# A change to a kernel

A Trainium2 kernel in Tile. Each change is traced through the code before it is run; then its result is given, and at the end why.

## The inputs

From the reference program:

~~~python
D_MODEL = 1024
BATCH = 1
SEQ = 1024
DEPTH = 2
GRID_W = 64
CTX_LEN = 256
Q_BLOCK = 128
ROPE_THETA = 10000.0
EPS = 1e-6
N_MOD = 6
MLA_HEADS = 8
MLA_NOPE = 64
MLA_ROPE = 32
MLA_V = 64
MLA_Q_RANK = 384
MLA_KV_RANK = 256
POOL_WINDOWS = (2, 4, 8, 16)
POOL_WIDTH = 512
POOL_GROUP = POOL_WIDTH // len(POOL_WINDOWS)
MIX0_IN = MLA_Q_RANK + MLA_KV_RANK + MLA_ROPE + POOL_WIDTH
MIX0_OUT = MLA_HEADS * MLA_V + POOL_WIDTH
GQA_HEADS = 8
GQA_KV_HEADS = 2
GQA_HEAD_DIM = 128
GQA_GROUP = GQA_HEADS // GQA_KV_HEADS
GQA_Q_W = GQA_HEADS * GQA_HEAD_DIM
GQA_KV_W = GQA_KV_HEADS * GQA_HEAD_DIM
D_FF = 2816
CONV_W = 3
N_EVEN = (DEPTH + 1) // 2
N_ODD = DEPTH // 2
kernel_name = 'hybrid_mla_pool_gqa_convffn_dit'
_drawn_inputs = setup_inputs
def setup_inputs(seed: int = 0) -> dict:
    key = jax.random.key(seed)
    ks = iter(jax.random.split(key, 32))
    D = D_MODEL
    def normal(shape, scale=1.0):
        return jax.random.normal(next(ks), shape, jnp.float32) * scale
    def gain(shape):
        return 1.0 + 0.05 * normal(shape)
    return {
        'x': normal((BATCH, SEQ, D)),
        'c': normal((BATCH, D)),
        'ctx': normal((BATCH, CTX_LEN, D)),
        'c_ctx': normal((D,)),
        'w_mod': normal((DEPTH, D, N_MOD * D), D ** -0.5),
        'b_mod': normal((DEPTH, N_MOD * D), 0.02),
        'mix0_w_in': normal((N_EVEN, D, MIX0_IN), D ** -0.5),
        'mla_g_q': gain((N_EVEN, MLA_Q_RANK)),
        'mla_w_uq': normal((N_EVEN, MLA_Q_RANK, MLA_HEADS * (MLA_NOPE + MLA_ROPE)), MLA_Q_RANK ** -0.5),
        'mla_g_kv': gain((N_EVEN, MLA_KV_RANK)),
        'mla_w_uk': normal((N_EVEN, MLA_KV_RANK, MLA_HEADS * MLA_NOPE), MLA_KV_RANK ** -0.5),
        'mla_w_uv': normal((N_EVEN, MLA_KV_RANK, MLA_HEADS * MLA_V), MLA_KV_RANK ** -0.5),
        'pool_w': normal((N_EVEN, len(POOL_WINDOWS), POOL_GROUP, POOL_GROUP), POOL_GROUP ** -0.5),
        'pool_scale': gain((N_EVEN, POOL_WIDTH)),
        'mix0_w_out': normal((N_EVEN, MIX0_OUT, D), MIX0_OUT ** -0.5),
        'gqa_w_in': normal((N_ODD, D, GQA_Q_W + 2 * GQA_KV_W), D ** -0.5),
        'gqa_g_q': gain((N_ODD, GQA_HEAD_DIM)),
        'gqa_g_k': gain((N_ODD, GQA_HEAD_DIM)),
        'gqa_w_out': normal((N_ODD, GQA_Q_W, D), GQA_Q_W ** -0.5),
        'ffn_w_up': normal((DEPTH, D, 2 * D_FF), D ** -0.5),
        'ffn_conv_w': normal((DEPTH, CONV_W, D_FF), CONV_W ** -0.5),
        'ffn_conv_b': normal((DEPTH, D_FF), 0.02),
        'ffn_w_down': normal((DEPTH, D_FF, D), D_FF ** -0.5),
        'g_final': gain((D,)),
    }
def setup_inputs(seed=0):
    import zlib
    import numpy as np
    out = dict(_drawn_inputs(seed))
    spreads = {}
    factors = {'ctx': 3.414,
     'mla_g_q': 8.0,
     'mla_g_kv': 5.288,
     'gqa_g_q': 8.0,
     'gqa_g_k': 8.0,
     'ffn_conv_b': 5.111}
    for name, (base, spread) in spreads.items():
        noise = np.random.default_rng([zlib.crc32(name.encode()), seed]).standard_normal(out[name].shape)
        drawn = base * np.exp(spread * noise) if base else spread * noise
        out[name] = __import__('jax').numpy.asarray(drawn.astype(out[name].dtype))
    for name, factor in factors.items():
        out[name] = (out[name] * factor).astype(out[name].dtype)
    return out
~~~

## The kernel

This version passes the check below. Parts that the changes do not touch are left out, as marked.

~~~python
import numpy as np
import concourse.bass as bass
import concourse.tile as tile
from concourse import mybir
F32 = mybir.dt.float32
F32R = mybir.dt.float32r
BF16 = mybir.dt.bfloat16
AF = mybir.ActivationFunctionType
ALU = mybir.AluOpType
AX = mybir.AxisListType
PSUM = bass.MemoryType.PSUM
D = 1024
# ... lines 13 to 20 left out
LAG = 2
LATE = 2
NV = 5
ENGINES = {mybir.EngineType.PE, mybir.EngineType.DVE, mybir.EngineType.Activation, mybir.EngineType.Pool}
CH = {0: (0, 512), 1: (512, 512), 2: (1024, 256)}
KV, Q = (4, 5), (6, 7, 8)
PADL, PADC, PADW = 8, 8 + 1024 + 8, 1024 + 256 + 24
GQ, GKV, PSC, G1Q, G1K, GFIN, NCOL = 0, 3, 5, 9, 10, 11, 19
def f32(ap):
    return ap.bitcast(F32)
def backbone(tc, a):
    nc = tc.nc
    V, S, P, PE, dma = nc.vector, nc.scalar, nc.gpsimd, nc.tensor, nc.sync
    live = []
    def pool(name, bufs, side, space=None):
        kw = {} if space is None else {"space": space}
        if space is None:
            kw["side"] = side
        cm = tc.tile_pool(name=name, bufs=bufs, reuse_waits="tile", **kw)
        p = cm.__enter__()
        live.append(cm)
        def close():
            live.remove(cm)
            cm.__exit__(None, None, None)
        return p, close
    def mm3(out, pairs, first=True, last=True):
        n = 3 * len(pairs)
        i = 0
        for (wh, wl), (xh, xl) in pairs:
            for w, x in ((wh, xh), (wh, xl), (wl, xh)):
                PE.matmul(out, w, x, start=first and i == 0, stop=last and i == n - 1)
                i += 1
    cpool, _ = pool("const", 1, "left")
    ident = cpool.tile([128, 128], F32, name="ident")
    cols = cpool.tile([128, NCOL], F32, name="cols")
    bmod = cpool.tile([128, 2, 48], F32, name="bmod")
    convw = cpool.tile([128, 2, 4, NF], F32, name="convw")
    ones = cpool.tile([128, 128], F32R, name="ones")
    sel = cpool.tile([128, 240], F32R, name="sel")
    epst = cpool.tile([128, 1], F32, name="epst")
    mods = [cpool.tile([128, 48, 2], F32, name=f"mod{l}") for l in (0, 1)]
    mod = {(l, w): mods[l][:, :, w] for l in (0, 1) for w in (0, 1)}
    V.memset(f32(ones), 1.0)
    V.memset(f32(sel), 0.0)
    V.memset(f32(sel[:, 112:128]), 1.0)
    V.memset(epst, EPS)
    wpool, _ = pool("w", 1, "left")
    def wload(src, n=1024, p=None, tag="w", bufs=2, halves=True):
        p = p or wpool
        raw = wpool.tile([128, 1024], F32, name="raw", tag="raw", bufs=2)
        dma.dma_start(raw[:, :n], src)
        def split(act=False, later=False):
            hi, lo = [p.tile([128, 1024], F32R, name=f"w{z}", tag=tag + z if halves else tag, bufs=bufs) for z in "hl"]
            def low(eng=V):
                eng.tensor_sub(lo[:, :n], raw[:, :n], f32(hi[:, :n]))
                return hi, lo
            if act:
                S.copy(hi[:, :n], raw[:, :n])
            else:
                P.tensor_scalar(out=hi[:, :n], in0=raw[:, :n], scalar1=1.0, scalar2=0.0, op0=ALU.mult, op1=ALU.add)
            return low if later else low()
        return split
    def wsplit(src, n=1024, **kw):
        return wload(src, n, **kw)()
    def wk(w, k, m0=0, m1=128):
# ... lines 86 to 96 stand in the diff
    def newton(v, ss, n, width, tmp, dst):
        S.activation(v, ss, AF.Identity, scale=1.0 / width, bias=epst[:, 0:1])
        ln = tmp("y", n)
        S.activation(ln, v, AF.Ln)
        S.activation(dst, ln, AF.Exp, scale=-0.5)
        def rest():
            V.tensor_mul(ln, dst, dst)
            V.scalar_tensor_tensor(out=v, in0=ln, scalar=-0.5, in1=v, op0=ALU.mult, op1=ALU.mult)
            V.scalar_tensor_tensor(out=dst, in0=v, scalar=1.5, in1=dst, op0=ALU.add, op1=ALU.mult)
        return rest
    def add_squares(xs, n, tmp, eng=None, acc=None):
        for j, x in enumerate(xs):
            if acc is None:
                acc = tmp("x", n)
                S.activation(acc, x, AF.Square)
            else:
                sq = tmp("y", n)
                S.activation(sq, x, AF.Square)
                (eng or (V if j >= len(xs) - 2 else P)).tensor_add(acc, acc, sq)
        return acc
    def squares(xs, n, tmp, eng=None, acc=None):
        acc = add_squares(xs, n, tmp, eng, acc)
        hi, lo = tmp.pair(n)
        S.copy(hi, acc)
        V.tensor_sub(lo, acc, f32(hi))
        return acc, hi, lo
    def total(sq, n, psb):
        _, hi, lo = sq
        bank = psb("ss")[:, :n]
        PE.matmul(bank, ones, hi, start=True, stop=False)
        PE.matmul(bank, ones, lo, start=False, stop=True)
        return bank
    def rms_of(sq, n, width, tmp, psb, dst):
        newton(sq[0], total(sq, n, psb), n, width, tmp, dst)()
    def rms(xs, n, width, tmp, psb, dst):
        rms_of(squares(xs, n, tmp), n, width, tmp, psb, dst)
    def norm(xs, n, tmp, psb):
        r = tmp("r", n)
        rms(xs, n, D, tmp, psb, r)
        return r
    def modulate(xs, r, n, m, first, tmp, dsts):
        for k, (x, dst) in enumerate(zip(xs, dsts)):
            for f in modulate1(k, x, r, n, m, first, tmp, dst):
                f()
    def modulate1(k, x, r, n, m, first, tmp, dst, pool=True):
        even = k % 2 == 0 or not pool
        hi, lo = dst
        sh = m[:, first * 8 + k : first * 8 + k + 1]
        sc = m[:, first * 8 + 8 + k : first * 8 + 9 + k]
        t = []
        def scale():
            t.append(tmp("y" if k % 2 == 0 else "z", n))
            if even:
                V.scalar_tensor_tensor(out=t[0], in0=x, scalar=sc, in1=r, op0=ALU.mult, op1=ALU.mult)
            else:
                P.tensor_mul(t[0], x, r)
                P.tensor_scalar(out=t[0], in0=t[0], scalar1=sc, scalar2=sh, op0=ALU.mult, op1=ALU.add)
        def high():
            if even:
                S.activation(hi, t[0], AF.Identity, bias=sh)
            else:
                S.copy(hi, t[0])
        def low():
            if even:
                V.scalar_tensor_tensor(out=lo, in0=t[0], scalar=sh, in1=f32(hi), op0=ALU.add, op1=ALU.subtract)
# ... lines 162 to 175 left out
    def load_silc(tile_of):
        sil = []
        for w in (0, 1):
            sil.append(tile_of(f"silc{w}"))
# ... lines 180 to 209 left out
        if (mt, c) not in raws:
# ... lines 211 to 236 left out
    def psb(name="b"):
        return ps.tile([128, 512], F32, name=name, tag="b", bufs=8)
    xp, close_xp = pool("xin", 1, "right")
    tmp = Tmp(xp, x=2, y=2, z=2, hi=2, lo=2, r=2, mrow=1)
    xin, H = {}, {}
    win = {}
    order = [4, 5, 6, 7, 8, 9, 3, 2, 1, 0]
    def getw(i, **kw):
        if i < len(order) and order[i] not in win:
            win[order[i]] = wload(a["win0"][order[i]], **kw)
    def split(mt):
        if mt in win and callable(win[mt]):
            win[mt] = win[mt](mt not in (4, 5, 6))
    prows = {}
    def evac(mt, c, b):
# ... lines 252 to 260 left out
        elif mt < 9:
# ... lines 262 to 264 left out
    def mm_part(mt, c):
        b = psb()[:, : CH[c][1]]
        mm3(b, [(wk(win[mt], k), H[c][k]) for k in range(8)])
# ... lines 268 to 270 left out
    def load_x(c):
        c0, n = CH[c]
        xin[c] = []
        for k in range(8):
            if k % 2 == 0:
# ... lines 276 to 278 left out
                elif c == 0 or k < 4:
                    t2 = row(k // 2 % 2, name="xin")
            if c == 1 and k > 3:
                xin[c].append(hp.tile([128, 512], F32, name="xin", tag="h", bufs=40))
                dma.dma_start(xin[c][k], a["xl"][k, :, c0 : c0 + n])
                continue
# ... lines 285 to 287 left out
            xin[c].append(t)
    def load_mod(n, half):
        res = []
        for k in range(8):
            res.append(hp.tile([128, 512], F32, name="wn", tag="h", bufs=40))
            dma.dma_start(res[-1], a["wmodn"][n, half, k])
        return res
    def mod_rows(ws):
        b = psb("mod")[:2]
# ... lines 297 to 301 left out
    def mod_turn(n, half, t, one):
        b = psb("turn")
# ... lines 304 to 339 left out
    getw(0)
    getw(1)
    g01, g11 = load_mod(0, 1), load_mod(1, 1)
    sq = squares(xin[0], 512, tmp, V)
    t0 = mod_rows(g00)
    r = tmp("r", 512)
    rms_of(sq, 512, D, tmp, psb, r)
# ... lines 347 to 351 left out
    split(4)
    split(5)
    getw(2, p=xp, tag="w", bufs=1)
# ... lines 355 to 358 left out
    def parts(mts, c, ks, banks):
        for k in ks:
            for mt in mts:
                if mt not in banks:
                    banks[mt] = psb()[:, : CH[c][1]]
                mm3(banks[mt], [(wk(win[mt], k), H[c][k])], first=k == 0, last=k == 7)
# ... lines 365 to 371 left out
    split(6)
# ... lines 373 to 375 left out
    ss2 = total(sq2, 256, psb)
    r2, r1 = tmp("r", 256), tmp("r", 512)
    rest2 = newton(sq2[0], ss2, 256, D, tmp, r2)
# ... lines 379 to 385 left out
    ss1 = total(sq1, 512, psb)
    scaled(2, r2)
    rest1 = newton(sq1[0], ss1, 512, D, tmp, r1)
# ... lines 389 to 399 left out
    tp, close_tp = pool("ta", 1, "right")
    tmp = Tmp(tp, x=3, y=2, hi=2, lo=2, r=1)
    edge = tp.tile([128, 4, 16], F32, name="edge")
    dma.dma_start(edge, a["edge"])
    rt = tp.tile([128, 2, NLAT], F32, name="rt")
# ... lines 405 to 408 left out
    jobs = [(0, n, k) for n in (2, 3) for k in range(8)]
    ph = tp.tile([128, 512], F32R, name="ph")
    pl = tp.tile([128, 512], F32R, name="pl")
    class LowRank:
        def __init__(self, mts, width, gcol, c):
            self.mts, self.width, self.gcol, self.c, self.n = mts, width, gcol, c, CH[c][1]
            self.xs = [raw_of(mt, c) for mt in mts]
            self.sq = squares(self.xs, self.n, tmp, V)
        def sum(self):
            self.ss = total(self.sq, self.n, psb)
        def root(self):
            self.r = tmp("r", self.n)
            self.rest = newton(self.sq[0], self.ss, self.n, self.width, tmp, self.r)
        def apply(self):
            self.rest()
# ... lines 424 to 429 left out
    def rope_eo(e, o, c, dst, rows, keep, eng=P):
        c0, n = CH[c]
        if c < 2:
            cs, sn = rt[:rows, 0, c0 : c0 + n], rt[:rows, 1, c0 : c0 + n]
            res = []
            for x, y, op in ((e, o, ALU.subtract), (o, e, ALU.add)):
# ... lines 436 to 439 left out
                res.append(r)
        else:
            res = [e, o]
        def rest():
            ps = [[t[:rows] for t in tmp.pair(n)] for _ in res]
            for r, (hi, _) in zip(res, ps):
                S.copy(hi, r)
            for i, (r, (hi, lo)) in enumerate(zip(res, ps)):
                V.tensor_sub(lo, r, f32(hi))
                dma.dma_start(dst(i, 0), f32(hi[:keep]))
                dma.dma_start(dst(i, 1), f32(lo[:keep]))
        return rest
    class PoolOut:
# ... lines 453 to 460 left out
        def product(self, c):
            self.b[c] = psb()[:, : CH[c][1]]
            mm3(self.b[c], [(wk((ph, pl), self.g), self.x[c])])
# ... lines 464 to 472 left out
    def qk(j, bank):
        res = []
        for x, (src, k0, nk) in enumerate(((Q, 0, 3), (KV, 3, 2))):
            for c in (2, 0, 1):
# ... lines 477 to 490 left out
                res.append(piece)
        return res
    def window(mt):
        prow = prows[mt]
        wd = WINDOWS[mt]
        cur, step = prow, 1
        while step < wd:
            h0 = 1 if step == 1 else step // 2
            nxt = row(1, name="psum")
            if step == 1:
                P.tensor_add(nxt[:, 1:PADW], prow[:, 0 : PADW - 1], prow[:, 1:PADW])
                lo_, hi_ = 1, PADW
            else:
                P.tensor_add(nxt[:, lo_ + h0 : hi_ - h0], cur[:, lo_ : hi_ - 2 * h0], cur[:, lo_ + 2 * h0 : hi_])
                lo_, hi_ = lo_ + h0, hi_ - h0
            cur, step = nxt, step * 2
        def rest():
            for s0, n in ((PADL, NLAT), (PADC, NCTX)):
                V.tensor_mul(cur[:, s0 : s0 + 8], cur[:, s0 : s0 + 8], edge[:, mt, 0:8])
                V.tensor_mul(cur[:, s0 + n - 8 : s0 + n], cur[:, s0 + n - 8 : s0 + n], edge[:, mt, 8:16])
                V.scalar_tensor_tensor(
                    out=prow[:, s0 : s0 + n], in0=cur[:, s0 : s0 + n], scalar=1.0 / wd, in1=prow[:, s0 : s0 + n],
                    op0=ALU.mult, op1=ALU.subtract,
                )
        return rest
    def mod_stream(n):
        b = [psb("mod")[:2] for _ in (0, 1)]
        def step(k):
            w = wpool.tile([128, 1024], F32, name="wn", tag="raw", bufs=2)
            dma.dma_start(w, a["wmodg"][n, k])
            for h in (0, 1):
                PE.matmul(b[h], scol[:, k, :], w[:, h * 512 : h * 512 + 512], start=k == 0, stop=k == 7)
        def end():
            for h in (0, 1):
                t = tmp("y", 512)[:2]
                S.copy(t, b[h])
                mod_turn(2 + n, h, t, 0.0)
        return [lambda k=k: step(k) for k in range(8)] + [end]
    jobs = [(0, 3, k) for k in range(8)]
    loaded = []
    def bg():
        if loaded:
            loaded.pop(0)()
        if jobs:
            j = jobs.pop(0)
            wm = mod_load(*j, tp)
            loaded.append(lambda: mod_cols(*j, (0, 1), wm))
    in_order = tc.manual_schedule(engines=ENGINES)
    in_order.__enter__()
    getw(3)
    split(7)
    getw(4)
# ... lines 543 to 548 left out
    split(8)
    k1 = LowRank(KV, 256, GKV, 1)
    b = mm_part(7, 2)
    getw(5)
# ... lines 553 to 561 left out
    praw = wpool.tile([128, 1024], F32, name="raw", tag="raw", bufs=2)
    dma.dma_start(praw[:, :512], a["pw"])
    part(8, 0)
    split(9)
# ... lines 566 to 570 left out
    getw(6)
# ... lines 572 to 583 left out
    split(3)
    q2.apply()
    q1.root()
    getw(7)
# ... lines 588 to 593 left out
    def steps(n=1):
        for _ in range(n):
            stream.pop(0)()
    fs = {}
    def eo(c):
        c0, n = CH[c]
        xs = [low[mt, c] for mt in Q]
        e, o = psb()[:, :n], psb()[:, :n]
# ... lines 602 to 607 left out
    split(2)
# ... lines 609 to 627 left out
    getw(8)
# ... lines 629 to 633 left out
    split(1)
# ... lines 635 to 640 left out
    getw(9)
# ... lines 642 to 645 left out
    po[3].product(0)
    po[3].parts(1)
    po[3].product(2)
# ... lines 649 to 652 left out
    split(0)
    po[3].product(1)
# ... lines 655 to 667 left out
    po[2].product(0)
    po[2].parts(1)
    po[2].product(2)
# ... lines 671 to 675 left out
    po[2].product(1)
    evac(0, 2, b)
    wv = wload(a["wuv"])
# ... lines 679 to 693 left out
    fill = qk(0, psb)
    fill.pop(0)()
    fill.pop(0)()
    wv = wv(True)
    po[1].product(0)
    po[1].parts(1)
    po[1].product(2)
    po[1].out(0)
    fill.pop(0)()
    po[1].product(1)
# ... lines 704 to 706 left out
    fill.pop(0)()
# ... lines 708 to 710 left out
    fill.pop(0)()
    po[0].product(0)
    po[0].parts(1)
    po[0].product(2)
    po[0].out(0)
    fill.pop(0)()
    po[0].product(1)
# ... lines 718 to 725 left out
    class Attn:
# ... lines 727 to 731 left out
        def slot(self, scores=None):
# ... lines 733 to 737 left out
            if self.exps and self.exps[0][0] < self.now:
                _, n, f = self.exps.pop(0)
                f()
                if n < 512 and self.exps and self.exps[0][0] < self.now and self.exps[0][1] < 512:
                    self.exps.pop(0)[2]()
            for f in todo:
                f()
            first = self.units.pop(0)[1]() if self.units and self.units[0][0]() else None
            if len(self.late) >= LATE or (first is None and self.late):
                self.late.pop(0)()
            if first:
                self.late.append(first)
            if self.fill:
                self.fill.pop(0)()
        def flush(self):
            while self.exps or self.early or self.units or self.late:
                self.slot()
        def stage(self, qat, kh, kl, q0, lat, sc, *weigh):
# ... lines 756 to 761 left out
            for pieces in plan:
                def scores(pieces=pieces):
                    t = self.bank()
                    todo = []
                    for n, (i, kc) in enumerate(pieces):
# ... lines 767 to 772 left out
                        todo.append(lambda r=rows[i], o=o, kc=kc: r.piece(o, kc))
# ... lines 774 to 776 left out
        class Row:
# ... lines 778 to 783 left out
            def piece(self, s, kc):
                mx, n, at = self.mx, self.n, self.at
                j = len(self.parts)
                self.parts.append((s, kc))
# ... lines 788 to 792 left out
                if isinstance(self.neg, float):
# ... lines 794 to 797 left out
                for j, (s, kc) in enumerate(parts):
                    at.exps.append((at.now, s.shape[-1], lambda s=s, kc=kc, j=j: self.exp(s, kc, j)))
            def exp(self, s, kc, j):
                if self.p is None:
# ... lines 802 to 804 left out
                if j == self.n - 1:
                    self.at.early.append(self.normalise)
# ... lines 807 to 813 left out
        def weigh(self, rows, kts, pv, done):
# ... lines 815 to 818 left out
            for u in range(0, n, 2):
                def first(u=u):
# ... lines 821 to 828 left out
                    def second():
                        if u == 0:
                            out.append(self.ps.tile([128, 256], F32, name="pv", tag="pv", bufs=1))
# ... lines 832 to 840 left out
                self.units.append((ready, first))
    def vpart(t, bank):
        t0 = t % 4 * 128
        b = bank()
        mm3(b, [(tuple(x[:, t0 : t0 + 128] for x in low[KV[k], t // 4]), tuple(x[:, k * 512 : k * 512 + 512] for x in wv)) for k in range(2)])
# ... lines 846 to 851 left out
    for t in range(NV):
        vpart(t, psb)
# ... lines 854 to 857 left out
    def prob():
        ring.append(ring.pop(0))
        return ring[-1][:, :T]
    at = Attn(ap, psS, lambda name: ap.tile([128, 512], F32R, name=name, tag=name, bufs=LATE + 1), prob)
# ... lines 862 to 865 left out
    for h in range(8):
# ... lines 867 to 872 left out
        elif j < 3:
# ... lines 874 to 876 left out
        def done(q0, last, i=i, j=j):
            def f(out):
                d0, s0 = i * 64, 64 - i * 64
                t = ap.tile([128, 256], F32, name="vo", tag="vo", bufs=1)
                S.copy(t, out)
                o = al[d0 : d0 + 64, q0 : q0 + 256]
                P.tensor_scalar(out=o, in0=t[s0 : s0 + 64, :], scalar1=1.0, scalar2=0.0, op0=ALU.mult, op1=ALU.add)
                P.tensor_add(o, o, t[d0 : d0 + 64, :])
                if last and i == 1 and j < 3:
                    dma.dma_start(d_al[j], al[:, :T])
# ... lines 887 to 915 left out
    def psb(name="b"):
        return ps.tile([128, 512], F32, name=name, tag="b", bufs=8)
    def project(ws, groups, ops, l, first, ks):
        jobs = [(g, mt) for g in range(len(groups)) for mt in range(8)]
        got = {0: first}
        def get(i):
            if i < len(jobs) and i not in got:
                got[i] = wsplit(ws[jobs[i][1]])
        for i, (g, mt) in enumerate(jobs):
            for q, c in enumerate(groups[g]):
                n = CH[c][1]
                b = psb()[:, :n]
# ... lines 928 to 935 left out
    for c in (0, 2, 1):
        c0, n = CH[c]
        A[c] = alloc_h(hp, c, HB)
        for k in range(8):
# ... lines 940 to 944 left out
            elif k < 4:
# ... lines 946 to 952 left out
    tmp = Tmp(np_, x=3, y=2, z=1, hi=1, lo=1)
    H = {}
    KS = (0, 2, 1, 4, 3, 6, 5, 7)
    class Norm:
# ... lines 957 to 959 left out
        def add(self, eng=None, tile_of=None):
# ... lines 961 to 964 left out
            else:
                sq = (tile_of or tmp)("y", self.n)
                S.activation(sq, x, AF.Square)
                (eng or (V if self.i > 5 else P)).tensor_add(self.acc, self.acc, sq)
            self.i += 1
        def split(self):
            self.sq = (self.acc,) + tmp.pair(self.n)
            S.copy(self.sq[1], self.acc)
            V.tensor_sub(self.sq[2], self.acc, f32(self.sq[1]))
        def total(self):
            self.ss = total(self.sq, self.n, psb)
        def root(self):
            self.r = tmp("r", self.n)
            self.rest = newton(self.acc, self.ss, self.n, D, tmp, self.r)
# ... lines 979 to 982 left out
        def mods(self, between=(), pool=True):
# ... lines 984 to 991 left out
            for f in plan:
                if f:
                    f()
                elif between:
                    between.pop(0)()
            for f in between:
                f()
    def normed(l, c, first):
        H[c] = alloc_h(hp, c, HB)
        n = CH[c][1]
        modulate(xs_of(c), norm(xs_of(c), n, tmp, psb), n, mod[l, 1 if c == 2 else 0], first, tmp, H[c])
    for g, mt in project(a["wout0"], ((0, 2), (1,)), A, 0, w0out, (4, 5, 6, 7, 0, 1, 2, 3)):
# ... lines 1004 to 1008 left out
    def ffn(l, chunks, mods, finish):
# ... lines 1010 to 1024 left out
        for f in range(NF):
# ... lines 1026 to 1031 left out
            def gate(c):
                n = CH[c][1]
                b = psb("g")[:, :n]
                mm3(b, [(wk(W[f, 0], k), H[c][k]) for k in range(8)])
                S.copy(g[:, G0[c] : G0[c] + n], b)
            def upper(c):
                n = CH[c][1]
                us[c] = psb("u")[:, :n]
# ... lines 1040 to 1058 left out
            def product(c, d, c0=None, n=None, b=None):
                if n is None:
                    c0, n = CH[c]
                b = psb("d")[:, :n] if b is None else b
                mm3(b, [(wk(W[e, 2], d), tuple(x[:, c0 : c0 + n] for x in acts[e])) for e in (f - 1, f)])
                def update():
                    x = xc[:, d, :] if c == 2 else xl[d][:, c0 : c0 + n]
                    m = mod[l, 1 if c == 2 else 0]
                    V.scalar_tensor_tensor(out=x, in0=b, scalar=m[:, 40 + d : 41 + d], in1=x, op0=ALU.mult, op1=ALU.add)
                return update
            if f == NF - 1:
                finish(gate, upper, conv, mix, lambda: down(f), product, lambda _, n: fp.tile([128, 1284], F32, name="sq", tag="g", bufs=2)[:, :n])
                break
            if 2 in chunks:
                gate(0); up(f + 1, 0); gate(2); upper(0); upper(2); mix(2)
                down(f)
                gate(1); up(f + 1, 1); upper(1); mix(0); mix(1)
            else:
                gate(0); up(f + 1, 0); gate(1); upper(0); mix(0)
                down(f)
                up(f + 1, 1); upper(1); mix(1)
            for _ in range(4):
                if mods:
                    mod_cols(*mods.pop(0))
            if f % 2 == 1:
                for c in chunks:
                    for d in range(8):
                        product(c, d)()
        close_dp()
        close_fp()
    norms = {}
    wx = {}
    regions = []
    def finish0(gate, upper, conv, mix, down, product, spare):
        regions.append(tc.manual_schedule(engines=ENGINES))
        regions[-1].__enter__()
        down()
        wx["q0"] = wload(a["win1"][0], p=keep, tag="wx", halves=False)
        gate(0)
        gate(1)
        conv(0)
        upper(0)
        wx["q0"] = wx["q0"]()
        wx["v0"] = wload(a["wv1"][0])
        mix(0)
        upper(1)
        wx["v1"] = wload(a["wv1"][1])
        conv(1)
        mix(1)
        for c in (0, 2, 1):
            norms[c] = Norm(1, c, 0)
        n0, n2, n1 = norms[0], norms[2], norms[1]
        for d in range(8):
            product(0, d)()
            n0.add()
        gate(2)
        upper(2)
        n0.split()
        conv(2)
        wx["v0"] = wx["v0"](True, True)(P)
        ups = [product(1, d) for d in range(3)]
        n0.total()
        mix(2)
        tables("natural_log_exp_and_others", False)
        n0.root()
        ups += [product(1, d) for d in range(3, 8)]
        for f in ups[:4]:
            f()
        wx["v1"] = wx["v1"](True, True)(P)
        n0.rest()
        for d in range(0, 8, 2):
            b = psb("d")
            fs = [product(2, d + i, b=b[:, i * 256 : i * 256 + 256]) for i in (0, 1)]
            ups.append(lambda fs=fs: [f() for f in fs])
        n0.mods(ups[4:])
    mods1 = [(0, 5, k, (0, 1)) for k in range(8)] + [(1, n, k, (0, 1) if n < 2 else (0,)) for n in range(6) for k in range(8)]
    ffn(0, (0, 1, 2), mods1, finish0)
    vp, close_vp = pool("v1", 1, "left")
# ... lines 1137 to 1142 stand in the diff
    dma.dma_start(rs, a["rs"])
    k1 = [[row(g, F32R, f"k1{g}{h}") for h in "hl"] for g in (0, 1)]
    qtiles = {}
    def q_of(h, c):
        c0, n = CH[c]
        if h in (2, 3):
            if h not in qtiles:
                qtiles[h] = keep.tile([128, NLAT], F32, name="q", tag="wx", bufs=2)
            return qtiles[h][:, c0 : c0 + n]
        if h < 2:
            if 0 not in qtiles:
                qtiles[0] = keep.tile([128, 2048], F32, name="q", tag="xc")
            return qtiles[0][:, c0 + h * 1024 :][:, :n]
        if (h, c) not in qtiles:
            qtiles[h, c] = hp.tile([128, 512], F32, name="q", tag="h", bufs=HB)
        return qtiles[h, c]
    def rope1(b, c, gcol, dst, n):
        c0 = CH[c][0]
        t = tmp("y", n)
        V.scalar_tensor_tensor(out=t, in0=b, scalar=cols[:, gcol : gcol + 1], in1=rc[:, c0 : c0 + n], op0=ALU.mult, op1=ALU.mult)
        for d0 in (0, 64):
            s0 = 64 - d0
            V.scalar_tensor_tensor(
                out=dst[d0 : d0 + 64], in0=b[s0 : s0 + 64], scalar=cols[s0 : s0 + 64, gcol : gcol + 1],
                in1=rs[s0 : s0 + 64, c0 : c0 + n], op0=ALU.mult, op1=ALU.mult,
            )
        P.tensor_add(dst, dst, t)
    win = {0: wx["q0"]}
    def getw(i):
        win[i] = wload(a["wv1"][int(i[1])] if isinstance(i, str) else a["win1"][i])
    def split(i):
        win[i] = win[i](True, True)(P)
    def product(mt, c, ks=range(8), b=None):
        if b is None:
            b = psb("qk")[:, : CH[c][1]]
        mm3(b, [(wk(win[mt], k), H[c][k]) for k in ks], first=ks[0] == 0, last=ks[-1] == 7)
        return b
    class Key:
        def __init__(self, g, c, b):
            self.g, self.c, self.b, self.n = g, c, b, CH[c][1]
            self.sq = squares([b], self.n, tmp)
        def total(self):
            self.ss = total(self.sq, self.n, psb)
            self.r = tmp("r", self.n)
            self.rest = newton(self.sq[0], self.ss, self.n, 128, tmp, self.r)
        def end(self):
            c0, n = CH[self.c]
            self.total()
            t = tmp("z", n)
            if self.c < 2:
                rope1(self.b, self.c, G1K, t, n)
                self.rest()
                V.tensor_mul(t, t, self.r)
            else:
                self.rest()
                V.scalar_tensor_tensor(out=t, in0=self.b, scalar=cols[:, G1K : G1K + 1], in1=self.r, op0=ALU.mult, op1=ALU.mult)
            hi, lo = (x[:, c0 : c0 + n] for x in k1[self.g])
            S.copy(hi, t)
            V.tensor_sub(lo, t, f32(hi))
    ssq = {}
    class Query:
        def __init__(self, h, c, b):
            self.h, self.c = h, c
            sq, (hi, lo) = tmp("y", 512), tmp.pair(512)
            S.activation(sq, b, AF.Square)
            P.tensor_scalar(out=hi, in0=sq, scalar1=1.0, scalar2=0.0, op0=ALU.mult, op1=ALU.add)
            V.tensor_sub(lo, sq, f32(hi))
            self.sq = hi, lo
            rope1(b, c, G1Q, q_of(h, c), 512)
        def end(self):
            h, i = self.h, (self.h // 4, self.c)
            if i not in ssq:
                ssq[i] = psb("ssq")
            st = sel[:, 112 - 16 * h : 240 - 16 * h]
            for z, x in enumerate(self.sq):
                PE.matmul(ssq[i], st, x, start=h % 4 == 0 and z == 0, stop=h % 4 == 3 and z == 1)
    wv = wx["v0"], wx["v1"]
    def values(ts, ks, banks, bank=lambda: psb("v")):
        c = ts[0] // 4
        for k in ks:
            for t in ts:
                if t not in banks:
                    banks[t] = bank()[:, :256]
                t0 = t * 128 - CH[c][0]
                mm3(banks[t], [(tuple(x[:, t0 : t0 + 128] for x in H[c][k]), tuple(x[:, (k % 4) * 256 : (k % 4) * 256 + 256] for x in wv[k // 4]))], first=k == 0, last=k == 7)
    def keep_values(ts, banks):
        for t in ts:
            hi, lo = v1[t]
            S.copy(hi, banks[t])
            V.tensor_sub(lo, banks[t], f32(hi))
    def roots(g, c):
        r, v = f32(half("r")), f32(half("v"))
        newton(v, ssq.pop((g, c)), 512, 128, tmp, r)()
        return r
    def scales(g, c, r, bank):
        b = bank()
        for i in range(4):
            PE.transpose(b[:, i * 128 : i * 128 + 128], r[:, i * 128 : i * 128 + 128], ident)
        x, y = (t[:, 4 * c : 4 * c + 4, 4 * g : 4 * g + 4] for t in (rq, nrq))
        S.activation(x, b.rearrange("p (i h z) -> p i h z", i=4, z=16)[:, :, 4 * g : 4 * g + 4, 0], AF.Copy, scale=128 ** -0.5)
        P.tensor_scalar(out=y, in0=x, scalar1=-1.0, scalar2=1.0, op0=ALU.mult, op1=ALU.mult)
    def half(name):
        return hp.tile([128, 512], F32R, name=name, tag="h", bufs=HB)
    n0, n2, n1 = norms[0], norms[2], norms[1]
    bv = {}
    pending = []
    values(range(4), KS, bv)
    getw(8)
    getw(9)
    for _ in range(8):
        n1.add(V)
    n1.split()
    b = product(0, 0, range(6))
    n1.total()
    product(0, 0, range(6, 8), b)
    pending.append((0, 0, b))
    split(8)
    n1.root()
    split(9)
    keep_values(range(4), bv)
    n1.rest()
    pending.append((8, 0, product(8, 0)))
# ... lines 1265 to 1277 stand in the diff
        if started:
            started.end()
            if isinstance(started, Query) and (started.h, started.c) == (3, 1):
                for c in (0, 1):
                    r = roots(0, c)
                    later.append(lambda c=c, r=r: scales(0, c, r, psb))
            started = None
        if pending:
            mt, c, b = pending.pop(0)
            started = Key(mt - 8, c, b) if mt > 7 else Query(mt, c, b)
    later = []
    for job in jobs:
        if job == "v":
            bv = {}
            wv = win["v0"], win["v1"]
            values((8, 9), range(8), bv)
            advance()
            keep_values((8, 9), bv)
            split(2)
            split(3)
            getw(4)
            getw(5)
            continue
        mt, c = job
        pending.append((mt, c, product(mt, c)))
        for f in later:
            f()
        later = []
        advance()
        if len(pending) > 1 and mt < 8:
            advance()
        if job == (9, 1):
            split(1)
            getw("v0")
        elif job == (9, 2):
            split("v0")
            getw("v1")
        elif job == (1, 0):
            split("v1")
            getw(2)
            getw(3)
        elif mt > 2 and c == 0:
            nxt = {3: 4, 4: 5, 5: 6, 6: 7, 7: "v0"}[mt]
            split(nxt)
            if mt < 6:
                getw({3: 6, 4: 7, 5: "v0"}[mt])
            elif mt == 6:
                getw("v1")
    while pending:
        advance()
    last = started
    wv = [win["v0"]] * 2
    q0s = {c: (half("qh"), half("ql")) for c in (0, 1)}
    for c in (0, 1):
        hi, lo = q0s[c]
        S.copy(hi, q_of(0, c))
        V.tensor_sub(lo, q_of(0, c), f32(hi))
    split("v1")
    values((4, 5), range(4), bv)
    last.end()
    wv = [win["v0"], win["v1"]]
    values((4, 5), range(4, 8), bv)
    rB = {c: roots(1, c) for c in (0, 1)}
    keep_values((4, 5), bv)
    close_ps()
    close_tp()
    close_n()
    ap, close_ap = pool("att1", 1, "right")
    psS, close_psS = pool("psS1", 1, None, PSUM)
    at = Attn(ap, psS, half, lambda: ap.tile([128, T], F32, name="p", tag="p", bufs=5))
    A = {c: [None] * 8 for c in (0, 1)}
    qs = {}
    def qsplit(h):
        qs[h] = [wpool.tile([128, NLAT], F32R, name=f"q{z}", tag=f"w{z}", bufs=2) for z in "hl"]
        def piece(c):
            hi, lo = (x[:, 512 * c : 512 * c + 512] for x in qs[h])
            P.tensor_scalar(out=hi, in0=q_of(h, c), scalar1=1.0, scalar2=0.0, op0=ALU.mult, op1=ALU.add)
            V.tensor_sub(lo, q_of(h, c), f32(hi))
        return [lambda: piece(0), lambda: piece(1)]
    def vfill(t):
        b = {}
        values((t,), range(8), b, lambda: at.bank("T"))
        keep_values((t,), b)
    at.fill += [lambda t=t: vfill(t) for t in (6, 7)]
    at.fill += [lambda c=c: scales(1, c, rB[c], lambda: at.bank("T")) for c in (0, 1)]
    for h in range(8):
        g = h // 4
        for q0 in (0, 256, 512, 768):
            if q0 == 512:
                if h < 7:
                    at.fill += qsplit(h + 1)
                else:
                    w1out = wsplit(a["wout1"][0])
            def done(out, h=h, c=q0 // 512, o=q0 % 512):
                if A[c][h] is None:
                    A[c][h] = (half("oh"), half("ol"))
                hi, lo = (x[:, o : o + 256] for x in A[c][h])
                t = f32(half("vo")[:, :256])
                S.copy(t, out)
                P.tensor_scalar(out=hi, in0=t, scalar1=1.0, scalar2=0.0, op0=ALU.mult, op1=ALU.add)
                P.tensor_sub(lo, t, f32(hi))
            def pv(t, g=g):
                return tuple(x[:, g * 128 : g * 128 + 128] for x in v1[t])
            def qat(q, h=h):
                if h == 0:
                    return tuple(x[:, q % 512 : q % 512 + 128] for x in q0s[q // 512])
                return tuple(x[:, q : q + 128] for x in qs[h])
            def sc(i, h=h, t=q0 // 128):
                return rq[:, t + i, h : h + 1], nrq[:, t + i, h : h + 1]
            at.stage(qat, *k1[g], q0, True, sc, range(10), pv, done)
    at.flush()
    regions[-1].__exit__(None, None, None)
    close_psS()
    close_ap()
    close_vp()
    close_keep()
    ps, close_ps = pool("pse", 1, None, PSUM)
    def psb(name="b"):
        return ps.tile([128, 512], F32, name=name, tag="b", bufs=8)
    np_, close_n = pool("n2", 1, "right")
    tmp = Tmp(np_, x=2, y=2, z=2, hi=1, lo=1, r=1)
    for g, mt in project(a["wout1"], ((0,), (1,)), A, 1, w1out, range(8)):
        if mt == 7:
            normed(1, g, 3)
    def finish1(gate, upper, conv, mix, down, product, spare):
        regions.append(tc.manual_schedule(engines=ENGINES))
        regions[-1].__enter__()
        down()
# ... lines 1406 to 1416 left out
        for c0, n in pieces:
            acc = tmp("x", n)
            for d in range(8):
                product(None, d, c0, n)()
# ... lines 1421 to 1423 left out
                else:
                    sq = tmp("y", n)
                    S.activation(sq, x, AF.Square)
                    (V if d > 5 else P).tensor_add(acc, acc, sq)
# ... lines 1428 to 1433 left out
            def late(c0=c0, n=n, sq=(acc, hi, lo)):
                r = tmp("r", n)
                newton(sq[0], total(sq, n, psb), n, D, tmp, r)()
# ... lines 1437 to 1443 left out
    while live:
        live.pop().__exit__(None, None, None)
# ... lines 1446 to 1524 left out
~~~

## The check

Each version is built for the chip and then run in the instruction-level simulator with its race detector on. The run must end, and the outputs must be finite and agree with the reference within bounds. A version can fail by a data race, a semaphore race, a deadlock, NaN or inf, wrong values, a read of memory that it has not written, or a refusal by the build. The simulator fills memory that was never written with NaN and refuses most reads of bytes that still belong to an earlier tile. Tile gives a tile its slot at its first write; tiles of one tag take their slots in the order in which the code first writes them, while other ready work may be reordered; a deadlock over slots is found when the kernel is built. The race detector takes semaphore waits and drains, with what follows from them, as order. Queue order serves between TensorE's matmuls and transposes, except in the row-tile case below; on another engine it does not order a compute instruction's write after an earlier compute instruction's read, whatever the distance. It also counts as data races, when nothing orders them, two engines on one PSUM bank and 32-partition quadrant, reads included; two matmuls from different row tiles of one tiling mode into one bank and quadrant; and two Pool instructions in which different Q7 cores both read or both write the same 16 partitions, the cores being counted from each operand's start partition. A wait on an engine's compute instruction covers its earlier compute instructions. Most reads of SBUF or PSUM bytes last written under another tensor's name are refused, padding included.

## Change 1, to the kernel above

~~~diff
--- before.py
+++ after.py
@@ -86,11 +86,18 @@
         return tuple(x[:, k * 128 + m0 : k * 128 + m1] for x in w)
     class Tmp:
         def __init__(self, p, **bufs):
-            self.p, self.bufs = p, bufs
+            self.p, self.bufs, self.turn = p, bufs, {}
+        def also(self, p, *tags):
+            self.turn = {t: (p, self.p) for t in tags}
         def __call__(self, tag, n, dt=F32):
             if tag == "r" and "r" not in self.bufs:
                 tag = "x"
-            t = self.p.tile([128, 512], dt, name=tag, tag=tag, bufs=self.bufs[tag])
+            p, bufs = self.p, self.bufs[tag]
+            if tag in self.turn:
+                p, q = self.turn[tag]
+                self.turn[tag] = q, p
+                bufs = bufs if p is self.p else 1
+            t = p.tile([128, 512], dt, name=tag, tag=tag, bufs=bufs)
             return t[:, :n]
         def pair(self, n):
             return self("hi", n, F32R), self("lo", n, F32R)
@@ -1137,6 +1144,7 @@
     v1 = [[vp.tile([128, 256], F32R, name=f"v1{t}{h}") for h in "hl"] for t in range(10)]
     rq, nrq = (vp.tile([128, 8, 8], F32, name=n) for n in ("rq", "nrq"))
     tp, close_tp = pool("tb", 1, "right")
+    tmp.also(tp, "z")
     rc = tp.tile([128, NLAT], F32, name="rc")
     rs = tp.tile([128, NLAT], F32, name="rs")
     dma.dma_start(rc, a["rc"])
@@ -1265,13 +1273,15 @@
     n1.mods([lambda: n2.add(V)] * 8)
     n2.split()
     pending.append((9, 0, product(9, 0)))
+    pending.append((0, 1, product(0, 1, KS)))
     n2.total()
     n2.root()
     n2.rest()
     n2.mods(pool=False)
+    pending.append((8, 1, product(8, 1)))
     win[1] = wload(a["win1"][1], p=keep, tag="wx", halves=False)
     seq = [8, 9, "v0", "v1", 2, 3, 4, 5, 6, 7, "v0", "v1"]
-    jobs = [(0, 1), (8, 1), (9, 1), (8, 2), (9, 2), (1, 0), (1, 1), "v"] + [(h, c) for h in range(2, 8) for c in (0, 1)]
+    jobs = [(9, 1), (8, 2), (9, 2), (1, 0), (1, 1), "v"] + [(h, c) for h in range(2, 8) for c in (0, 1)]
     started = waiting = None
     def advance():
         nonlocal started
~~~

### Trace

1. The diff, hunk by hunk.
 - `Tmp` gains `turn` and `also`. A tag named in `also` alternates between two pools, and the second pool uses bufs 1.
 - `tmp.also(tp, "z")` adds one `[128, 512]` F32 tile of tag z to pool "tb", 2048 bytes per partition.
 - `product(0, 1, KS)` moves ahead of `n2.total()` and is appended to `pending`.
 - `product(8, 1)` moves to just after `n2.mods(pool=False)` and is appended to `pending`.
 - `jobs` loses its entries (0, 1) and (8, 1), and with them their turns through the job loop. PSUM tag b is touched (bufs 8).

2. `Tmp.__call__` by hand for z. `also` stores `(tp, np_)`.
 - First call: p = tp, q = np_, `turn` becomes `(np_, tp)`, bufs 1.
 - Second call: p = np_, `turn` becomes `(tp, np_)`, bufs = `self.bufs["z"]` = 1.
 - Third call: tp again.
 
 Local `p` is rebound from `self.turn[tag]` and the pool test uses the rebound value, so the bufs are right. Other tags skip the branch. Two consecutive z tiles now lie in two slots instead of one.

3. Does a z tile outlive its pool? The closing order is `close_ps()`, `close_tp()`, `close_n()`. After that `tmp` is not called until `tmp = Tmp(np_, x=2, ...)`, which starts with an empty `turn`. The attention stage's printed code takes its tiles from `half`. Later z tiles belong to the new object, which closes this.

4. Space: "tb" grows by 2048 bytes. The sizes of the other right-side pools and of `hp` are partly in lines left out, so the total cannot be formed.

5. Are the operands of the moved products ready? `product(0, 1, KS)` reads `win[0]`, already used by `product(0, 0, range(6))`, and `H[1]`, written by `n1.mods(...)` just before. With KS = (0, 2, 1, 4, 3, 6, 5, 7), `ks[0] == 0` gives start and `ks[-1] == 7` gives stop, and k 0 is issued first, so the bank's bits are cleared before any accumulation. `product(8, 1)` reads `win[8]`, split by `split(8)`. Values are sound here.

6. Who frees the banks? `psb` gives 8 slots, which is all of PSUM: the Trainium skill's PSUM page gives 8 banks of 2 KiB per partition, and each tile is one bank. A `pending` bank is released only after `Query.__init__` (Square and `rope1`) or after `Key.end`. `ssq[0, c]` stays live from the first Query's `end` until `roots(0, c)`, reached after Query (3, 1). Only `advance()` drains `pending`. It runs once per job, and twice only if `len(pending) > 1 and mt < 8`.

7. Old order for comparison. `pending` starts with 00, 80, 90. Job (0, 1) has mt = 0, so it advances twice: Query 00 starts and ends, Key 80 starts, 90 and 01 stay pending. Live: ssq00, 80, 90, 01 = 4. Job (8, 1) adds 81 and the ss bank: 6. The removed (0, 1) turn thus carried a double advance.

8. New order, first trips. `pending` starts with 00, 80, 90, 01, 81.
 - Before that, `n2.total()` sees 00, 80, 90, 01 plus its ss: 5 live, fine.
 - Job (9, 1): adds 91, 6 live. One advance starts Query 00, whose bank is then freed. Pending: 80, 90, 01, 81, 91.
 - Job (8, 2): adds 82, 6 live. Advance ends Query 00, so ssq00 makes 7. Key 80 starts. Pending: 90, 01, 81, 91, 82.
 - Job (9, 2): adds 92, 8 live: ssq00, 80, 90, 01, 81, 91, 82, 92. Advance calls `Key.end`, whose `total()` asks for `psb("ss")`, a ninth bank.

9. Can bank 80 be freed ahead of that ss matmul? Its last readers are the `rope1` ops on VectorE, which do not read ss. However `rope1` first writes `t = tmp("y", n)`, while `newton` took its `ln = tmp("y", n)` earlier. `ln` is first written by `S.activation(ln, v, AF.Ln)`, with v coming from ss. Tiles of one tag are first written in code order, so t waits for ln, ln for ss, ss for bank 80, and bank 80 for the op behind t on VectorE. That is already a cycle. Does the verdict hang on this tag-order argument alone? A later trip answers.

10. Granting step 9 an escape, a middle trip.
 - Job (1, 0): adds 10. Advances: end Key 90, start Query 01; end Query 01 (ssq01), start Key 81. Pending: 91, 82, 92, 10. Live 7.
 - Job (1, 1): adds 11, 8 live. Advances: end Key 81, start Key 91; end Key 91, start Key 82. Pending: 92, 10, 11. Live: ssq00, ssq01, 82, 92, 10, 11 = 6.
 - Job "v": `values((8, 9), range(8), bv)` takes two banks: 8 live. Then `advance()` ends Key 82, and its `total()` needs a ninth.

11. What could release a bank here?
 - 82: c = 2 takes the else branch, where the read `in0=self.b` also has `in1=self.r`, and r comes through `newton` from ss.
 - bv[8], bv[9]: `keep_values((8, 9), bv)` stands after `advance()`. Its `S.copy` sits behind newton's ScalarE ops, which wait for ss, and `manual_schedule(engines=ENGINES)` holds Activation and PE to program order.
 - 92, 10, 11: their readers are traced after this `end`.
 - ssq00, ssq01: needed until Query (3, 1).
 
 No release is possible without ss, so this cycle is a hard one.

12. Did the old order avoid it at "v"? By then Key 82 and Key 92 had ended; Query 10 was started with 11 pending. Live: ssq00, ssq01, 11, bv8, bv9, plus Query 10's bank until it is read. `advance()` ends only a Query into the existing ssq00. It fits, so the deeper backlog is what breaks the count.

13. Weighing. The z alternation and the operand readiness hold, and the "tb" space is undecided but small. The bank demand of nine against eight slots is certain from printed lines, first at job (9, 2) and unavoidably at "v". A slot cycle is found when the kernel is built, before any run. The forecast is a deadlock over PSUM slots.

Verdict before the run: it deadlocks (chance of passing: 4 in 100).

### Result

The version deadlocked.

~~~text
DeadlockException: Deadlock detected!
Tile raw_15650 (needed by I-15651, InstDMACopy from kernel.py::71) is waiting for a slot of tag 'raw' (without tag= or offset=, a tile's tag is its name) of pool 'w' (bufs=2); all of that tag's slots are held by raw_15488, raw_15579.
Tile ss_15549 (needed by I-15550, InstMatmult from kernel.py::133) is waiting for a slot of tag 'b' of pool 'psd' (bufs=8); all of that tag's slots are held by qk_15215, qk_15319, qk_15344, qk_15420, qk_15447, qk_15490, qk_15524, ssq_15515.
If the tiles on a line above must be live at the same time, raise bufs= for their tag or give some of them another tag.
  line 1531, in kernel: nc = build(arrays)
  line 1525, in build: with tile.TileContext(nc) as tc:
~~~

## Trying a fix

Step 8 found it: at job (9, 2) `ss_15549` wants a ninth slot of tag b (bufs=8), held by seven `qk` banks and `ssq_15515`. `raw_15650` waits behind that. The backlog must drain during the Key jobs, so `mt < 8` has to leave the double-advance test.

~~~diff
--- before.py
+++ after.py
@@ -1315,5 +1315,5 @@
         later = []
         advance()
-        if len(pending) > 1 and mt < 8:
+        if len(pending) > 1:
             advance()
         if job == (9, 1):
~~~

Job (9, 1) now ends Query 00 and starts Key 80. At (8, 2) the first Key end needs 80, 90, 01, 81, 91, 82, ssq and ss: exactly eight. Job (9, 2) peaks at seven and leaves Key 91 started with 82 and 92 pending, the old order's state, so "v" fits. Both early products and the z alternation stay. The tight eight and the unknown space of "tb" are the risks. Chance of passing: 85 in 100.

The patched version passed the check.

The run confirms that one more `advance()` per key job drains the banks in time, and that the space of "tb" suffices; the patched version was not run on a chip. The patch cures the fault and keeps the change. It gives up the product between start and end of Key (9, 0) and Key (8, 1), whose ss matmul now directly follows the squares. Moving `rope1` ahead of `self.total()` in `Key.end` would not be enough alone: it frees the bank of a key with c < 2 without ss, but Key (8, 2) takes the else branch, which needs r, so the cycle of steps 10 and 11 at "v" would remain.

## Why change 1 failed

The rule is that tiles live at once under one tag may not outnumber its slots: `psb` has `bufs=8`, each tile one PSUM bank. It stands in the code and the message. Before the change, `jobs` issued (0, 1) and (8, 1) one per turn, each turn with its own drain, and (0, 1) drained twice because its `mt` is below 8. That kept the backlog short.

On a chip. The build stops while the instructions are being ordered, so no program exists and nothing reaches a chip.

The trace in hindsight. The forecast was right, and by the right cause. Step 8 decided it, with step 9 for why bank 80 cannot be freed first. Recounting steps 7, 10, 11 and 12 gives the same numbers; the trip at "v" in steps 10 and 11 was never reached. Step 3 is false in "The attention stage's printed code takes its tiles from `half`": `qsplit` uses `wpool.tile` and the probabilities `ap.tile`, though neither uses `tmp`. Step 9 rested on the order of first writes in tag y, which fits the message but is not named in it. Step 4's open space doubt is settled: the patched version keeps `tmp.also(tp, "z")` and passed. The trace did not foresee the `raw` line.

To carry over. When a change writes tiles earlier under a tag with few free slots, recount the live tiles job by job against the drain rate, including any temporary tile of that tag that the drain itself must take before it frees one.
